# Stick-breaking attention: the suffix-sum matmuls over softplus move from fp32 operands to split high and low f32r operands

A Trainium2 kernel in raw Bass, reviewed for correctness before it was run.

## The reference

~~~python
import math
import jax, jax.numpy as jnp
from jax import lax
import numpy as np
D_MODEL = 2048
BATCH = 1
SEQ = 256
DEPTH = 1
CHUNK = 64
Q_BLOCK = 128
HEAD_DIM = 128
SB_HEADS = 8
DN_HEADS = 8
SB_WIDTH = SB_HEADS * HEAD_DIM
DN_WIDTH = DN_HEADS * HEAD_DIM
MIX_WIDTH = SB_WIDTH + DN_WIDTH
SHORT_CONV = 4
FFN_CONV = 3
D_FF = 5632
IN_COLS = 3 * SB_WIDTH + 4 * DN_WIDTH + 2 * DN_HEADS
EPS = 1e-6
kernel_name = "sb_gdn_hybrid_convffn_block"
def rmsnorm(x, gain):
    xf = x.astype(jnp.float32)
    y = xf * lax.rsqrt(jnp.mean(xf * xf, axis=-1, keepdims=True) + EPS)
    return (y * gain.astype(jnp.float32)).astype(x.dtype)
def l2norm(x):
    xf = x.astype(jnp.float32)
    return xf * lax.rsqrt(jnp.sum(xf * xf, axis=-1, keepdims=True) + EPS)
def causal_dwconv(x, w):
    K = w.shape[0]
    T = x.shape[1]
    xp = jnp.pad(x, ((0, 0), (K - 1, 0), (0, 0)))
    out = xp[:, 0:T] * w[0]
    for j in range(1, K):
        out = out + xp[:, j:j + T] * w[j]
    return out
def _heads(t, n):
    B, T, _ = t.shape
    return t.reshape(B, T, n, HEAD_DIM).transpose(0, 2, 1, 3)
def stick_breaking_attention(q, k, v):
    B, H, T, Dh = q.shape
    scale = Dh ** -0.5
    outs = []
    for blk in range(T // Q_BLOCK):
        q0 = blk * Q_BLOCK
        kend = q0 + Q_BLOCK
        z = jnp.einsum('bhqd,bhkd->bhqk', q[:, :, q0:kend], k[:, :, :kend]).astype(jnp.float32) * scale
        t_idx = q0 + jnp.arange(Q_BLOCK)[:, None]
        s_idx = jnp.arange(kend)[None, :]
        valid = s_idx < t_idx
        log_beta = jax.nn.log_sigmoid(z)
        log_1m = jnp.where(valid, jax.nn.log_sigmoid(-z), 0.0)
        later = lax.cumsum(log_1m, axis=3, reverse=True) - log_1m
        att = jnp.where(valid, jnp.exp(log_beta + later), 0.0)
        outs.append(jnp.einsum('bhqk,bhkd->bhqd', att.astype(v.dtype), v[:, :, :kend]))
    return jnp.concatenate(outs, axis=2)
def gated_delta_rule(q, k, v, g, beta):
    out_dtype = v.dtype
    B, H, T, Dk = q.shape
    Dv = v.shape[-1]
    C = CHUNK
    N = T // C
    q = q.astype(jnp.float32) * (Dk ** -0.5)
    k = k.astype(jnp.float32)
    v = v.astype(jnp.float32)
    beta = beta.astype(jnp.float32)
    q = q.reshape(B, H, N, C, Dk)
    k = k.reshape(B, H, N, C, Dk)
    v = v.reshape(B, H, N, C, Dv)
    beta = beta.reshape(B, H, N, C)
    g = jnp.cumsum(g.astype(jnp.float32).reshape(B, H, N, C), axis=-1)
    causal = jnp.tril(jnp.ones((C, C), dtype=bool))
    strict = jnp.tril(jnp.ones((C, C), dtype=bool), k=-1)
    diff = g[..., :, None] - g[..., None, :]
    decay = jnp.where(causal, jnp.exp(jnp.where(causal, diff, 0.0)), 0.0)
    k_beta = k * beta[..., None]
    v_beta = v * beta[..., None]
    L = jnp.where(strict, jnp.einsum('bhncd,bhnmd->bhncm', k_beta, k) * decay, 0.0)
    eye = jnp.eye(C, dtype=jnp.float32)
    T_mat = lax.linalg.triangular_solve(eye + L, jnp.broadcast_to(eye, L.shape),
                                        left_side=True, lower=True, unit_diagonal=True)
    u = jnp.einsum('bhncm,bhnmd->bhncd', T_mat, v_beta)
    w = jnp.einsum('bhncm,bhnmd->bhncd', T_mat, k_beta * jnp.exp(g)[..., None])
    qk_intra = jnp.where(causal, jnp.einsum('bhncd,bhnmd->bhncm', q, k) * decay, 0.0)
    g_last = g[..., -1]
    k_to_end = k * jnp.exp(g_last[..., None] - g)[..., None]
    q_decay = q * jnp.exp(g)[..., None]
    def step(S, xs):
        u_i, w_i, qa_i, qd_i, kt_i, gl_i = xs
        v_new = u_i - jnp.einsum('bhcd,bhde->bhce', w_i, S)
        o = jnp.einsum('bhcd,bhde->bhce', qd_i, S) + jnp.einsum('bhcm,bhme->bhce', qa_i, v_new)
        S = S * jnp.exp(gl_i)[..., None, None] + jnp.einsum('bhcd,bhce->bhde', kt_i, v_new)
        return S, o
    to_scan = lambda t: jnp.moveaxis(t, 2, 0)
    xs = (to_scan(u), to_scan(w), to_scan(qk_intra), to_scan(q_decay), to_scan(k_to_end),
          jnp.moveaxis(g_last, 2, 0))
    S0 = jnp.zeros((B, H, Dk, Dv), dtype=jnp.float32)
    _, o = lax.scan(step, S0, xs)
    o = jnp.moveaxis(o, 0, 2).reshape(B, H, T, Dv)
    return o.astype(out_dtype)
def token_mixer(xn, w_in, sb_out_gain, dn_conv_w, dn_a_log, dn_dt_bias, dn_out_gain, w_out):
    B, T, _ = xn.shape
    proj = jnp.einsum('btd,dc->btc', xn, w_in)
    sizes = (SB_WIDTH, SB_WIDTH, SB_WIDTH, 3 * DN_WIDTH, DN_WIDTH, DN_HEADS, DN_HEADS)
    offs = np.cumsum(sizes)[:-1].tolist()
    sb_q, sb_k, sb_v, dn_qkv, dn_z, dn_b, dn_a = jnp.split(proj, offs, axis=-1)
    o_sb = stick_breaking_attention(_heads(sb_q, SB_HEADS), _heads(sb_k, SB_HEADS), _heads(sb_v, SB_HEADS))
    o_sb = rmsnorm(o_sb.transpose(0, 2, 1, 3), sb_out_gain).reshape(B, T, SB_WIDTH)
    dn_qkv = jax.nn.silu(causal_dwconv(dn_qkv, dn_conv_w))
    dq, dk, dv = jnp.split(dn_qkv, 3, axis=-1)
    q = l2norm(_heads(dq, DN_HEADS))
    k = l2norm(_heads(dk, DN_HEADS))
    v = _heads(dv, DN_HEADS)
    beta = jax.nn.sigmoid(dn_b.astype(jnp.float32)).transpose(0, 2, 1)
    g = -(jnp.exp(dn_a_log.astype(jnp.float32)) *
          jax.nn.softplus(dn_a.astype(jnp.float32) + dn_dt_bias.astype(jnp.float32))).transpose(0, 2, 1)
    o_dn = gated_delta_rule(q, k, v, g, beta).transpose(0, 2, 1, 3)
    o_dn = rmsnorm(o_dn, dn_out_gain) * jax.nn.silu(dn_z.reshape(B, T, DN_HEADS, HEAD_DIM))
    o_dn = o_dn.reshape(B, T, DN_WIDTH).astype(xn.dtype)
    mix = jnp.concatenate([o_sb.astype(xn.dtype), o_dn], axis=-1)
    return jnp.einsum('btc,cd->btd', mix, w_out)
def conv_ffn(xn, w_up, ffn_conv_w, ffn_conv_b, w_down):
    h = jnp.einsum('btd,df->btf', xn, w_up)
    h = causal_dwconv(h, ffn_conv_w) + ffn_conv_b
    gate, val = jnp.split(h, 2, axis=-1)
    return jnp.einsum('btf,fd->btd', jax.nn.gelu(gate, approximate=True) * val, w_down)
def setup_inputs(seed: int = 0) -> dict:
    key = jax.random.key(seed)
    ks = jax.random.split(key, 20)
    f32 = jnp.float32
    nrm = lambda k, shape, s: jax.random.normal(k, shape, f32) * s
    gain = lambda k, shape: 1.0 + 0.05 * jax.random.normal(k, shape, f32)
    dt = jnp.exp(jax.random.uniform(ks[5], (DEPTH, DN_HEADS), f32, math.log(1e-3), math.log(1e-1)))
    return {
        "x": jax.random.normal(ks[0], (BATCH, SEQ, D_MODEL), f32),
        "w_in": nrm(ks[1], (DEPTH, D_MODEL, IN_COLS), D_MODEL ** -0.5),
        "sb_out_gain": gain(ks[2], (DEPTH, HEAD_DIM)),
        "dn_conv_w": nrm(ks[3], (DEPTH, SHORT_CONV, 3 * DN_WIDTH), SHORT_CONV ** -0.5),
        "dn_a_log": jnp.log(jax.random.uniform(ks[4], (DEPTH, DN_HEADS), f32, 1.0, 16.0)),
        "dn_dt_bias": dt + jnp.log(-jnp.expm1(-dt)),
        "dn_out_gain": gain(ks[6], (DEPTH, HEAD_DIM)),
        "w_out": nrm(ks[7], (DEPTH, MIX_WIDTH, D_MODEL), MIX_WIDTH ** -0.5),
        "ln_mix_pre": gain(ks[8], (DEPTH, D_MODEL)),
        "ln_mix_post": gain(ks[9], (DEPTH, D_MODEL)),
        "w_up": nrm(ks[10], (DEPTH, D_MODEL, 2 * D_FF), D_MODEL ** -0.5),
        "ffn_conv_w": nrm(ks[11], (DEPTH, FFN_CONV, 2 * D_FF), FFN_CONV ** -0.5),
        "ffn_conv_b": nrm(ks[12], (DEPTH, 2 * D_FF), 0.01),
        "w_down": nrm(ks[13], (DEPTH, D_FF, D_MODEL), D_FF ** -0.5),
        "ln_ffn_pre": gain(ks[14], (DEPTH, D_MODEL)),
        "ln_ffn_post": gain(ks[15], (DEPTH, D_MODEL)),
    }
def reference(x, w_in, sb_out_gain, dn_conv_w, dn_a_log, dn_dt_bias, dn_out_gain, w_out,
              ln_mix_pre, ln_mix_post, w_up, ffn_conv_w, ffn_conv_b, w_down, ln_ffn_pre, ln_ffn_post):
    h = x
    for l in range(DEPTH):
        m = token_mixer(rmsnorm(h, ln_mix_pre[l]), w_in[l], sb_out_gain[l], dn_conv_w[l],
                        dn_a_log[l], dn_dt_bias[l], dn_out_gain[l], w_out[l])
        h = h + rmsnorm(m, ln_mix_post[l])
        f = conv_ffn(rmsnorm(h, ln_ffn_pre[l]), w_up[l], ffn_conv_w[l], ffn_conv_b[l], w_down[l])
        h = h + rmsnorm(f, ln_ffn_post[l])
    return h
_drawn_inputs = setup_inputs
def setup_inputs(seed=0):
    import zlib
    import numpy as np
    out = dict(_drawn_inputs(seed))
    spreads = {}
    factors = {'dn_out_gain': 2.669, 'ffn_conv_b': 7.09}
    for name, (base, spread) in spreads.items():
        noise = np.random.default_rng([zlib.crc32(name.encode()), seed]).standard_normal(out[name].shape)
        drawn = base * np.exp(spread * noise) if base else spread * noise
        out[name] = __import__('jax').numpy.asarray(drawn.astype(out[name].dtype))
    for name, factor in factors.items():
        out[name] = (out[name] * factor).astype(out[name].dtype)
    return out
~~~

## The kernel before

This version passed the check below.

Parts that the change does not touch are left out, as marked.

~~~python
from contextlib import ExitStack
import numpy as np
import concourse.bass as bass
from concourse import mybir
P = 128
T = 256
D = 2048
KT = D // P
DFF = 5632
FT = DFF // P
HEADS = 8
NJ = T // P
EPS = 1e-6
QSCALE = float(P) ** -0.5
GROUP = 4
CHUNK_K = 4
CHUNK = 2048
RAW = 4
PIECE = CHUNK // 4
RING = 8
AHEAD = 6
FIRST_WARM = 4
HIDDEN_AT = [3, 4, 6, 8]
BATCHES = 2
BH = HEADS // BATCHES
FEAT_GROUPS = 10
IN_GROUPS = 14
OUT_GROUPS = 4
SKIPPED = 4 * (IN_GROUPS - FEAT_GROUPS + OUT_GROUPS)
UP_STEPS = FT // GROUP
IN_CHUNKS = IN_GROUPS * 4
OUT_CHUNKS = OUT_GROUPS * 4
UP_CHUNKS = UP_STEPS * 8
NB = D // 512
DOWN_CHUNKS = NB * FT // 4
CHUNKS = IN_CHUNKS + OUT_CHUNKS + UP_CHUNKS + DOWN_CHUNKS
BASE = 16
LEVELS = 3
MASKED = 1.0e4
NBLK = P // BASE
UNITS = BH * NJ
ALL_UNITS = HEADS * NJ
GROUP_TILE = [8, 0, 16, 12, 4, 20, 32, 36, 40, 44]
CONV_GROUPS = 6
SILU_PLACE = [28, 44, 58, 76, 92, 115]
CONV_AT = [(3, 5, 7, 10)] + [(1, 3, 5, 7)] * 2 + [(1, 4, 7, 10)] * 2 + [(1, 3, 5, 8)]
# ... lines 47 to 50 left out
PLACE = {"ba": 10, "stat": 15, "ba_turn": 17, "scale": 16, "gate": 20, "gcum": 25, "grow": 28}
for _b, _l in enumerate((37, 104)):
    for _g in range(2):
        PLACE["kt", _b, _g] = _l + _g
        PLACE["kk", _b, _g] = _l + 2 + _g
        PLACE["low", _b, _g] = _l + 4 + _g
        PLACE["qk", _b, _g] = _l + 13 + _g
        PLACE["qa", _b, _g] = _l + 14 + _g
        PLACE["qt", _b, _g] = _l + 17 + _g
        PLACE["vt", _b, _g] = _l + 23 + _g
        PLACE["spread", _b, _g] = _l + 32 + _g
    PLACE["store", _b] = _l + 6
    PLACE["k_root", _b] = _l + 22
    for _i in range(BASE):
        PLACE["row", _b, _i] = _l + 17 + _i
    for _i in range(LEVELS):
        PLACE["x", _b, _i] = _l + (39, 47, 52)[_i]
        PLACE["y", _b, _i] = _l + (43, 49, 55)[_i]
    for _name, _n in (("z0", 57), ("s", 59), ("o0", 59), ("ks", 61), ("qs", 61), ("z1", 63), ("o1", 65), ("rs", 67)):
        PLACE[_name, _b] = _l + _n
PLACE["dm", 0], PLACE["dm", 1] = 34, 92
PLACE["dexp", 0], PLACE["dexp", 1] = 40, 96
PLACE["osq"] = 111
SB_PLACE = 174
for _r, (_s, _c, _a, _o) in enumerate(((174, 10, 19, 24), (200, 9, 14, 19))):
    for _i in range(BH):
        PLACE["z", BH * _r + _i] = _s + _i // 2
        PLACE["sp", BH * _r + _i] = _s + 2 + _i
        PLACE["c", BH * _r + _i] = _s + _c + _i // 2
        PLACE["av", BH * _r + _i] = _s + _a + _i // 2
        PLACE["ot", BH * _r + _i] = _s + _o + _i // 2
    PLACE["ln", _r] = _s + 4
    PLACE["norm", _r] = _s + _a + 2
PLACE["zmix", 0] = 217
PLACE["zturn", 0] = 221
def hybrid_block_kernel(nc, x, x_tok, wts, w_ba, pre_gains, post_gains, head_gains, dn_conv, dn_gate, ffn_cw, ffn_cb,
                        out):
    f32 = mybir.dt.float32
    f32r = mybir.dt.float32r
    ALU = mybir.AluOpType
    ACT = mybir.ActivationFunctionType
    ctx = ExitStack()
    with ctx:
        def sb(name, shape, dt=f32):
            return ctx.enter_context(nc.sbuf_tensor(name, shape, dt))
        def sem(name):
            return ctx.enter_context(nc.semaphore(name))
# ... lines 98 to 117 left out
        halfs = [half[:, i, :] for i in range(4)]
        base = (nc.sbuf_base + 63) // 64 * 64
        xhl = nc.alloc_sbuf_tensor_at("xhl", [P, KT, 2, T], f32r, offset=base)
        down = nc.alloc_sbuf_tensor_at("down", [P, NJ, D], f32, offset=base)
        down_gain = nc.alloc_sbuf_tensor_at("down_gain", [P, D], f32, offset=base + NJ * D * 4)
        down_sq = nc.alloc_sbuf_tensor_at("down_sq", [P, 4, 512], f32, offset=base + (NJ + 1) * D * 4)
        base += KT * 2 * T * 4
        room = (nc.sbuf_usable_end - base) // 4
        arena = nc.alloc_sbuf_tensor_at("arena", [P, room], f32, offset=base)
        act = nc.alloc_sbuf_tensor_at("ffn_act", [P, FT, 2, T], f32r, offset=base)
        mix = nc.alloc_sbuf_tensor_at("mix_hl", [P, KT, 2, T], f32r, offset=base)
        used = [0]
        def cut(n):
# ... lines 131 to 134 left out
        proj = cut(56 * T).rearrange("p (n t) -> p n t", t=T)
        a0 = 56 * T
        ltri = cut(UNITS * P).rearrange("p (u n) -> p u n", n=P)
        turned_at = used[0]
# ... lines 139 to 168 left out
        xsq = arena[:, 40 * T:40 * T + D]
        xdiag = arena[:, a0:a0 + T].rearrange("p (j c) -> p j c", j=NJ)
        xcopy = arena[:, a0 + T:a0 + T + NJ * D].rearrange("p (j d) -> p j d", j=NJ)
        wba = arena[:, 48 * T:48 * T + KT * 16].rearrange("p (k n) -> p k n", n=16)
        wba_hl = nc.alloc_sbuf_tensor_at("wba_hl", [P, KT, 2, 16], f32r, offset=base + 4 * 49 * T)
        out_gain = arena[:, 48 * T:56 * T]
        mixo = arena[:, 32 * T:48 * T].rearrange("p (j d) -> p j d", j=NJ)
        out_sq = arena[:, a0:a0 + 8 * 512].rearrange("p (n c) -> p n c", c=512)
        f0 = FT * 2 * T
        hsq = arena[:, a0:a0 + NJ * D].rearrange("p (j d) -> p j d", j=NJ)
        diag = arena[:, a0 + NJ * D:a0 + NJ * D + T].rearrange("p (j c) -> p j c", j=NJ)
        fhist = arena[:, f0:f0 + 4 * (T + 2)].rearrange("p (b t) -> p b t", b=4)
        f1 = f0 + 4 * (T + 2)
# ... lines 182 to 188 left out
            return col[:, name, u:u + 1]
        ps = [ctx.enter_context(nc.psum_tensor(f"bank{i}", [P, 512], f32)) for i in range(8)]
        raw_full = [sem(f"raw_full{i}") for i in range(RAW)]
        hi_ready = sem("hi_ready")
        lo_ready = sem("lo_ready")
        piece_used = sem("piece_used")
        half_ready = sem("half_ready")
        bank_free = sem("bank_free")
        out_done = sem("out_done")
        T_ = dict()
        def s(name):
            if name not in T_:
                T_[name] = sem(name)
            return T_[name]
        scratch = [nc.dram_tensor(f"base_rows{b}", (P, BH * BASE), f32, kind="Internal").ap() for b in range(BATCHES)]
        gate_rows = nc.dram_tensor("gate_rows", (ALL_UNITS, P), f32, kind="Internal").ap()
        spb = arena[:, a0:a0 + 4 * 1024].rearrange("p (b n) -> p b n", n=1024)
        SP = [spb[:, i, 0:384] for i in range(4)]
        AT = [spb[:, i, 384:768] for i in range(4)]
        SO_TOK = [spb[:, i, 768:1024] for i in range(4)]
        ZB = [ps[4], ps[5], ps[6], ps[7]]
        def flat(v):
            return v.rearrange("p u n -> p (u n)")
        state = flat(turned[:, 0:4, :])
        v_new = [flat(ltri[:, 0:4, :]), flat(ltri[:, 4:8, :])]
        def both_halves(at, i, lv):
            w = BASE << lv
            a = at + i * P
            two = arena[:, a:a + 2 * (BH * P + w)].rearrange("p (s x) -> p s x", s=2)[:, :, 0:P]
            return two.rearrange("p s (a q) -> p a s q", q=2 * w)[:, :, :, 0:w]
        def half_columns(v, lv, side):
            w = BASE << lv
            if len(v.shape) == 3:
                return v.rearrange("p u (a b r) -> p u a b r", b=2, r=w)[:, :, :, side, :]
            return v.rearrange("p (a b r) -> p a b r", b=2, r=w)[:, :, side, :]
        def block_n(b):
            return slice(8 * b, 8 * b + 8)
        def batch_dm(b):
            return dm[:, BH * b:BH * b + BH, :].rearrange("p h (j c) -> p (h j) c", j=NJ)
        def gate_rows_of(b):
            return col[:, GCUM, block_n(b)].rearrange("p (u o) -> p u o", o=1).to_broadcast([P, UNITS, P])
        def last_gate_rows(b):
            return col[:, GCUM, block_n(b)].rearrange("p (i j o) -> p i j o", j=NJ, o=1)[:, :, 1, :].to_broadcast([P, BH, P])
        block = ctx.enter_context(nc.Block())
        NX = 4
        @block.sync
        def _(sp):
            for q in range(NX):
                sp.dma_start(xfeat[:, 4 * q:4 * q + 4, :], x[:, 4 * q:4 * q + 4, :]).then_inc(s(f"x_in{q}"), 16)
                if q == 0:
                    sp.dma_start(raw[:, 0, 0:PIECE], wts[0, :, 0:PIECE]).then_inc(s("first_w"), 16)
                    sp.dma_start(raw[:, 0, PIECE:CHUNK], wts[0, :, PIECE:CHUNK]).then_inc(raw_full[0], 16)
                    continue
                sp.dma_start(raw[:, q, :], wts[q, :, :]).then_inc(raw_full[q], 16)
            sp.dma_start(xcopy, x_tok).then_inc(s("x_copy_in"), 16)
            at = [NX]
            def follow(place):
                while at[0] < min((place + 8) // 4 + RAW - 1, IN_CHUNKS):
                    c = at[0]
                    at[0] += 1
                    sp.wait_ge(lo_ready, 4 * (c + 1 - RAW))
                    sp.dma_start(raw[:, c % RAW, :], wts[c, :, :]).then_inc(raw_full[c % RAW], 16)
            follow(24)
            sp.wait_ge(s("xn_lo"), KT)
            sp.dma_start(res, x_tok).then_inc(s("x_tok_in"), 16)
            follow(PLACE["grow"])
            sp.wait_ge(s("grow_sb"), 1)
            sp.dma_start(gate_rows, grow).then_inc(s("gate_rows_in"), 16)
            sp.wait_ge(s("gate_rows_in"), 16)
            sp.dma_start(dm.rearrange("p h t -> p (h t)"),
                         gate_rows.rearrange("(a n) t -> a (n t)", a=1).to_broadcast([P, HEADS * T])
                         ).then_inc(s("dm_in"), 16)
            for b in range(BATCHES):
                follow(PLACE["store", b] + 1)
                sp.wait_ge(s("low_ready"), 2 * b + 2)
                for i in range(NBLK):
                    rows_ = slice(i * BASE, (i + 1) * BASE)
                    sp.dma_start(scratch[b].rearrange("p (u i) -> p u i", i=BASE)[rows_], ltri[rows_, 0:BH, rows_]
                                 ).then_inc(s("scratch_in"), 16)
                follow(PLACE["store", b] + 5)
                sp.wait_ge(s("scratch_in"), 16 * NBLK * (b + 1))
                for jh in range(2):
                    rows_ = slice(jh * BASE // 2, (jh + 1) * BASE // 2)
                    sp.dma_start(block_l[:, rows_].rearrange("p j u i -> p (j u i)"),
                                 scratch[b].rearrange("(n j) (o x) -> n o j x", j=BASE, o=1)[:, :, rows_, :].rearrange(
                                     "n o j x -> n o (j x)").to_broadcast([NBLK, BASE, BASE * BH * BASE // 2])
                                 ).then_inc(s(f"block_in{jh}"), 16)
            follow(16 * IN_GROUPS)
            with sp.Fori(IN_CHUNKS // RAW, CHUNKS // RAW) as i:
                for slot in range(RAW):
                    sp.wait_ge(lo_ready, i * (4 * RAW) + 4 * (slot + 1 - RAW))
                    sp.dma_start(raw[:, slot, :], wts[bass.ds(i * RAW + slot, 1), :, :].rearrange("a p n -> p (a n)")
                                 ).then_inc(raw_full[slot], 16)
            for j in range(NJ):
                for c in range(NB):
                    if j == NJ - 1 and c == 1:
                        sp.wait_ge(s("y_pool"), 1)
                    else:
                        sp.wait_ge(s("y_ready"), NB * j + c + 1 - (j == NJ - 1 and c > 1))
                    sp.dma_start(out[:, j, c * 512:(c + 1) * 512], res[:, j, c * 512:(c + 1) * 512]
                                 ).then_inc(out_done, 16)
            sp.wait_ge(out_done, 16 * NJ * NB)
        @block.gpsimd
        def _(pool):
# ... lines 293 to 339 left out
            def sb_sp_mask(h):
                pool.wait_ge(s("sp_ready"), h + 1)
                for lot in (0, 2 * P):
                    v = SP[h % BH][:, lot:lot + P]
                    ins = pool.affine_select(out=v, in_=v, compare_op=ALU.is_ge, fill=0.0, base=-1,
                                             pattern=[[1, P]], channel_multiplier=-1)
                ins.then_inc(s("sp_mask"), 1)
            def sb_att_mask(h):
                pool.wait_ge(s("att_exp"), h + 1)
# ... lines 349 to 371 left out
            step(pool.affine_select(out=tri, in_=tri, compare_op=ALU.is_ge, fill=0.0, base=0,
                                    pattern=[[-1, P]], channel_multiplier=1))
            pool.memset(neg1, -1.0).then_inc(s("tri_ready"), 1)
            follow(SB_PLACE - 1)
            for h in range(BH):
# ... lines 377 to 389 left out
            UG = (IN_CHUNKS + OUT_CHUNKS) // 4
# ... lines 391 to 395 left out
            def act_lo(i):
                for q in range(GROUP):
                    pool.wait_ge(s("act_hi"), i * 4 + (q + 1))
                    k = slice(i * 4 + q, i * 4 + q + 1) if isinstance(i, int) else bass.ds(i * 4 + q, 1)
                    pool.tensor_tensor(act[:, k, 1, :].rearrange("p a t -> p (a t)"), prod[:, q % 2, :],
                                       act[:, k, 0, :].rearrange("p a t -> p (a t)").bitcast(f32),
                                       ALU.subtract).then_inc(s("act_lo"), 1)
            up_scale(UG)
            with pool.Fori(0, UP_STEPS - 1) as i:
# ... lines 405 to 413 left out
        def _(act_e):
# ... lines 415 to 423 left out
            def halves(n, j, b, used):
                act_e.wait_ge(piece_used, used)
                act_e.wait_ge(bank_free, n + 1)
                nc.scalar.activation(halfs[j % 4], ps[b][:, T:2 * T], ACT.Copy).then_inc(half_ready, 1)
            def group_halves(g, j, skipped):
                halves(g * 4 + (j - skipped), j, j, g * 16 + (RING + 12 + j + 1))
# ... lines 430 to 501 left out
            act_e.wait_ge(s("wba_in"), 16)
            nc.scalar.activation(wba_hl[:, :, 0, :], wba[:, :, :], ACT.Copy).then_inc(s("wba_hi"), 1)
            follow(7)
            act_e.wait_ge(s("x_copy_in"), 16)
# ... lines 506 to 541 left out
            for b in range(BATCHES):
# ... lines 543 to 575 left out
                for g in range(2):
# ... lines 577 to 580 left out
                    for r in range(4):
                        u = 4 * g + r
                        h, j = h0 + u // 2, u % 2
                        ins = nc.scalar.activation(proj[:, 16 + h, j * P:(j + 1) * P], ps[6 + g][:, r * P:(r + 1) * P],
                                                   ACT.Copy, scale=c_(KC if j else KN, 8 * b + u))
                    ins.then_inc(s("vt_sb"), 1)
                def scaled_columns(dst, bank, name, j, done):
                    for i in range(BH):
                        cs = slice(i * P, (i + 1) * P)
                        ins = nc.scalar.activation(dst(i), bank[:, cs], ACT.Copy, scale=c_(name, 8 * b + 2 * i + j))
                    ins.then_inc(s(done), 1)
                follow(PLACE["z0", b])
# ... lines 593 to 595 left out
                act_e.wait_ge(s("s_mm"), b + 1)
                nc.scalar.activation(state, ps[5][:, :], ACT.Copy).then_inc(s("s_sb"), 1)
                follow(PLACE["o0", b] + 1)
                act_e.wait_ge(s("o0_mm"), b + 1)
                halves_of = otok[b].rearrange("p (i j) n -> p i j n", j=NJ)
                nc.scalar.activation(halves_of[:, :, 0, :], ps[4].rearrange("p (i n) -> p i n", n=P), ACT.Copy
                                     ).then_inc(s("o0_sb"), 1)
                follow(PLACE["qs", b])
                act_e.wait_ge(s("qs_mm"), b + 1)
                scaled_columns(lambda i: otok[b][:, 2 * i + 1, :], ps[7], EG, 1, "qs_sb")
                if b == 0:
                    decay(1)
                follow(PLACE["z1", b])
                act_e.wait_ge(s("z1_mm"), b + 1)
                nc.scalar.activation(v_new[1], ps[5][:, :], ACT.Copy).then_inc(s("v1_sb"), 1)
            follow(PLACE["o1", 1] + 1)
            act_e.wait_ge(s("o0_sb"), BATCHES)
            act_e.wait_ge(s("o1_sb"), BATCHES)
            out_squares_of(1)
            follow(PLACE["rs", 1] + 1)
            act_e.wait_ge(s("o_inv"), 1)
            nc.scalar.activation(col[:, RS, :], col[:, RS, :], ACT.Sqrt).then_inc(s("o_root"), 1)
            def sb_exp(h):
                act_e.wait_ge(s("z_mm"), h + 1)
                if h >= BH:
                    act_e.wait_ge(s("c_mm"), h - BH + 1)
                step(nc.scalar.activation(SP[h % BH], ZB[h % BH][:, 0:384], ACT.Abs))
                nc.scalar.activation(SP[h % BH], SP[h % BH], ACT.Exp, scale=-1.0).then_inc(s("sb_e"), 1)
            def sb_ln(h):
                act_e.wait_ge(s("sb_e"), h + 1)
                nc.scalar.activation(SP[h % BH], SP[h % BH], ACT.Ln, bias=1.0).then_inc(s("ln_ready"), 1)
            def sb_att(h):
                act_e.wait_ge(s("c_mm"), h + 1)
                if h >= BH:
                    act_e.wait_ge(s("av_mm"), h - BH + 1)
                nc.scalar.activation(AT[h % BH], ZB[h % BH][:, 0:384], ACT.Exp).then_inc(s("att_exp"), 1)
            def sb_square(h):
                act_e.wait_ge(s("av_mm"), h + 1)
                for j in range(NJ):
                    ins = nc.scalar.activation(squares[:, 2 * (h % BH) + j, :], ZB[h % BH][:, j * P:(j + 1) * P], ACT.Square,
                                               accum_out=c_(SO, 2 * h + j))
                ins.then_inc(s("so_sq"), 1)
            def sb_hi(h):
                follow(PLACE["ot", h] + 1)
                act_e.wait_ge(s("ot_mm"), h + 1)
                nc.scalar.activation(mix[:, 4 + h, 0, :], ZB[h % BH][:, T:2 * T], ACT.Copy).then_inc(s("sb_hi"), 1)
            def z_hi(b, g):
                act_e.wait_ge(s("zturn_mm"), 2 * b + g + 1)
                slot = (12 if b else 0) + 2 * g
                nc.scalar.activation(mix[:, slot:slot + 2, 0, :],
                                     ps[2 * b + g].rearrange("p (i t) -> p i t", t=T), ACT.Copy).then_inc(s("z_hi"), 1)
            for r in range(BATCHES):
                heads = range(BH * r, BH * r + BH)
                for h in heads:
                    follow(PLACE["sp", h] - 1)
                    sb_exp(h)
                follow(PLACE["ln", r])
                for h in heads:
                    sb_ln(h)
                for h in heads:
                    follow(PLACE["c", h] + 1)
                    sb_att(h)
                for h in heads:
                    follow(PLACE["av", h] + 1)
                    sb_square(h)
                follow(PLACE["norm", r] + 1)
                act_e.wait_ge(s("so_inv"), r + 1)
                nc.scalar.activation(col[:, SO, block_n(r)], col[:, SO, block_n(r)], ACT.Sqrt).then_inc(s("so_root"), 1)
                for h in heads:
                    sb_hi(h)
            follow(PLACE["zturn", 0] + 1)
            for g in range(2):
                z_hi(0, g)
            act_e.wait_ge(s("av_mm"), HEADS)
            act_e.dma_start(out_gain, post_gains[0, :, :]).then_inc(s("out_gain_in"), 16)
            follow(16 * IN_GROUPS)
            UG = IN_GROUPS + OUT_GROUPS
            def out_squares(c, tokens):
                for j in tokens:
                    if j == 0:
                        act_e.wait_ge(s("tok_mm"), IN_GROUPS - FEAT_GROUPS + c + 1)
# ... lines 677 to 685 left out
            def first_hi(j):
                for i in range(2):
                    act_e.wait_ge(s("ht_mm" if j else "first_mm"), i + 1)
                    for kk in range(2):
                        k = 2 * i + kk
                        nc.scalar.activation(xhl[:, k, 0, j * P:(j + 1) * P],
                                             ps[4 + i][:, (2 * kk + j) * P:(2 * kk + j + 1) * P], ACT.Copy,
                                             scale=gains[:, 1, k:k + 1]).then_inc(s("hn_hi" if j else "first_hi"), 1)
            for c in range(NB):
# ... lines 695 to 735 left out
            UC = IN_CHUNKS + OUT_CHUNKS
# ... lines 737 to 741 left out
            def act_hi(i, q):
                act_e.wait_ge(s("prod_ready"), i * 4 + (q + 5))
                nc.scalar.activation(act[:, bass.ds(i * 4 + q, 1), 0, :].rearrange("p a t -> p (a t)"),
                                     prod[:, q % 2, :], ACT.Copy).then_inc(s("act_hi"), 1)
            def with_work(g, work):
                slots(g, 0, 6)
# ... lines 748 to 761 left out
            DC = UC + UP_CHUNKS
# ... lines 763 to 796 left out
            v = down[:, NJ - 1, 512:1024]
            nc.scalar.activation(v, v, ACT.Copy, scale=stat[:, 2, NJ - 1:NJ]).then_inc(s("y_scaled"), 1)
        @block.vector
        def _(dve):
            V = nc.vector
# ... lines 802 to 806 left out
            def split(g, i):
                slot, quarter = (i // 4) % RAW, i % 4
                dve.wait_ge(hi_ready, g * 16 + (i + 1))
                V.tensor_tensor(w_lo[:, i % RING, :], raw[:, slot, quarter * PIECE:(quarter + 1) * PIECE],
                                w_hi[:, i % RING, :].bitcast(f32), ALU.subtract).then_inc(lo_ready, 1)
            def added(n_, j, b, out_):
                dve.wait_ge(half_ready, n_ + 1)
# ... lines 814 to 839 left out
            def input_lo(q, part=range(4)):
                for k in (4 * q + kk for kk in part):
                    dve.wait_ge(s("xn_hi"), k + 1)
                    V.scalar_tensor_tensor(xhl[:, k, 1, :], xfeat[:, k, :], gains[:, 0, k:k + 1],
                                           xhl[:, k, 0, :].bitcast(f32), ALU.mult, ALU.subtract).then_inc(s("xn_lo"), 1)
            input_lo(0, range(2))
            split(0, 0)
# ... lines 847 to 903 left out
            step(V.tensor_copy(col[:, GCUM, :], ps[6][:, 0:16]))
            V.tensor_tensor(col[:, KE, :], ps[6][:, 16:32], col[:, GCUM, :], ALU.subtract).then_inc(s("ke_arg"), 1)
            follow(PLACE["grow"])
            dve.wait_ge(s("grow_mm"), 1)
            V.tensor_copy(grow, ps[6][0:ALL_UNITS, 2 * P:3 * P]).then_inc(s("grow_sb"), 1)
            def gate_difference(b):
# ... lines 910 to 912 left out
                step(V.tensor_tensor(dm1[b], d.rearrange("p (i j) c -> p i j c", j=NJ)[:, :, 1, :], last_gate_rows(b),
                                     ALU.subtract))
                V.tensor_tensor(d, d, gate_rows_of(b), ALU.subtract).then_inc(s("ddiff"), 1)
            gate_difference(0)
            for b in range(BATCHES):
# ... lines 918 to 978 left out
                for lv in range(LEVELS):
# ... lines 980 to 982 left out
                    V.tensor_tensor(xb, ps[4].rearrange("p (u n) -> p u n", n=P),
                                    checker[:, lv:lv + 1, :].to_broadcast([P, BH, P]), ALU.mult).then_inc(s("x_sb"), 1)
                    follow(PLACE["y", b, lv])
                    dve.wait_ge(s("y_mm"), LEVELS * b + lv + 1)
# ... lines 987 to 1009 left out
                                            ALU.mult, ALU.mult))
                for i in range(BH):
                    v = proj[:, 16 + h0 + i, P:T]
                    ins = V.scalar_tensor_tensor(v, ps[6][:, i * P:(i + 1) * P], c_(NEG_CEG, 8 * b + 2 * i + 1), v,
                                                 ALU.mult, ALU.add)
                ins.then_inc(s("rhs1"), 1)
                follow(PLACE["o1", b])
                dve.wait_ge(s("qs_sb"), b + 1)
                dve.wait_ge(s("o1_mm"), b + 1)
                v = otok[b].rearrange("p (i j) n -> p i j n", j=NJ)[:, :, 1, :]
                V.tensor_tensor(v, v, ps[6].rearrange("p (i n) -> p i n", n=P), ALU.add).then_inc(s("o1_sb"), 1)
            step(V.tensor_scalar(col[:, QQ, :], col[:, QQ, :], EPS * P, EPS * EPS * P, ALU.mult, ALU.add))
            follow(PLACE["rs", 1])
            dve.wait_ge(s("o_sq"), BATCHES)
            step(V.scalar_tensor_tensor(col[:, RS, :], col[:, OO, :], 1.0 / P, col[:, QQ, :], ALU.mult, ALU.add))
            V.reciprocal(col[:, RS, :], col[:, RS, :]).then_inc(s("o_inv"), 1)
            def sb_softplus(h):
                follow(PLACE["sp", h] + 3)
                dve.wait_ge(s("ln_ready"), h + 1)
                V.scalar_tensor_tensor(SP[h % BH], ZB[h % BH][:, 0:384], 0.0, SP[h % BH], ALU.max, ALU.add
                                       ).then_inc(s("sp_ready"), 1)
            def z_mix(b):
                dve.wait_ge(s("z_gain"), 2 * b + 2)
                dve.wait_ge(s("o_root"), 1)
                for u in range(UNITS):
                    h, j = BH * b + u // 2, u % 2
                    ins = V.scalar_tensor_tensor(otok[b][:, u, :], otok[b][:, u, :], c_(RS, 8 * b + u),
                                                 ztok[:, j, h * P:(h + 1) * P], ALU.mult, ALU.mult)
                    if u % 4 == 3:
                        ins.then_inc(s("z_mix"), 1)
            def z_lo(b, g):
                dve.wait_ge(s("z_hi"), 2 * b + g + 1)
                slot = (12 if b else 0) + 2 * g
                V.tensor_tensor(mix[:, slot:slot + 2, 1, :], ps[2 * b + g].rearrange("p (i t) -> p i t", t=T),
                                mix[:, slot:slot + 2, 0, :].bitcast(f32), ALU.subtract).then_inc(s("z_lo"), 1)
            for r in range(BATCHES):
                heads = range(BH * r, BH * r + BH)
                bn = block_n(r)
                for h in heads:
                    sb_softplus(h)
                follow(PLACE["norm", r])
                dve.wait_ge(s("so_sq"), BH * (r + 1))
                step(V.tensor_scalar(col[:, SO, bn], col[:, SO, bn], 1.0 / P, EPS, ALU.mult, ALU.add))
                V.reciprocal(col[:, SO, bn], col[:, SO, bn]).then_inc(s("so_inv"), 1)
                dve.wait_ge(s("so_root"), r + 1)
                dve.wait_ge(s("small_in"), 32)
                for h in heads:
                    for j in range(NJ):
                        js = slice(j * P, (j + 1) * P)
                        ins = V.scalar_tensor_tensor(SO_TOK[h % BH][:, js], ZB[h % BH][:, js], c_(SO, 2 * h + j),
                                                     hgains[:, 0, :], ALU.mult, ALU.mult)
                    ins.then_inc(s("so_tok"), 1)
                if r:
                    follow(PLACE["zmix", 0])
                    z_mix(0)
                for h in heads:
                    follow(PLACE["ot", h] + 1)
                    dve.wait_ge(s("sb_hi"), h + 1)
                    V.tensor_tensor(mix[:, 4 + h, 1, :], ZB[h % BH][:, T:2 * T], mix[:, 4 + h, 0, :].bitcast(f32),
                                    ALU.subtract).then_inc(s("sb_lo"), 1)
            for g in range(2):
                follow(PLACE["zturn", 0] + 1 + g)
                z_lo(0, g)
            follow(16 * IN_GROUPS)
            UG = IN_GROUPS + OUT_GROUPS
# ... lines 1075 to 1094 left out
            def first_lo(j):
                for i in range(2):
                    dve.wait_ge(s("hn_hi" if j else "first_hi"), 2 * i + 2)
                    for kk in range(2):
                        k, t = 2 * i + kk, slice(j * P, (j + 1) * P)
                        V.scalar_tensor_tensor(xhl[:, k, 1, t], ps[4 + i][:, (2 * kk + j) * P:(2 * kk + j + 1) * P],
                                               gains[:, 1, k:k + 1], xhl[:, k, 0, t].bitcast(f32), ALU.mult, ALU.subtract
                                               ).then_inc(s("hn_lo" if j else "first_lo"), 1)
            def hidden_lo(c):
                for i in range(2):
                    dve.wait_ge(s("hn_hi"), 4 * c + 2 * i + 2)
                    for kk in range(2):
                        k = 4 * c + 2 * i + kk
                        V.scalar_tensor_tensor(xhl[:, k, 1, :], ps[4 + 2 * (c % 2) + i][:, kk * T:(kk + 1) * T],
                                               gains[:, 1, k:k + 1], xhl[:, k, 0, :].bitcast(f32), ALU.mult, ALU.subtract
                                               ).then_inc(s("hn_lo"), 1)
            dve.wait_ge(s("out_gain_in"), 16)
# ... lines 1112 to 1168 left out
            UC = IN_CHUNKS + OUT_CHUNKS
# ... lines 1170 to 1213 left out
            DC = UC + UP_CHUNKS
# ... lines 1215 to 1247 left out
        def _(pe):
            M = nc.tensor.matmul
# ... lines 1250 to 1418 left out
                each_head(ps[4], lambda i: qa[:, 2 * i, :], part(v_new[0]), "o0_mm")
                follow(PLACE["ks", b])
                pe.wait_ge(s("s_sb"), b + 1)
                each_head(ps[6], lambda i: proj[:, 8 + h0 + i, P:T], part(state), "ks_mm")
                each_head(ps[7], lambda i: proj[:, h0 + i, P:T], part(state), "qs_mm")
                follow(PLACE["z1", b])
                pe.wait_ge(s("rhs1"), b + 1)
                each_head(ps[5], lambda i: turned[:, BH + i, :], lambda i: proj[:, 16 + h0 + i, P:T], "z1_mm")
                follow(PLACE["o1", b])
                pe.wait_ge(s("v1_sb"), b + 1)
                each_head(ps[6], lambda i: qa[:, 2 * i + 1, :], part(v_new[1]), "o1_mm")
            def sb_z(h):
                follow(PLACE["z", h])
                zb = ZB[h % BH]
                if h >= BH:
                    pe.wait_ge(s("sb_lo"), h - BH + 1)
                M(zb[:, 0:T], proj[:, 40 + h, 0:P], proj[:, 32 + h, :], start=True, stop=False, skip_group_check=True)
                M(zb[:, T:T + P], proj[:, 40 + h, P:T], proj[:, 32 + h, P:T], start=False, stop=True,
                  skip_group_check=True).then_inc(s("z_mm"), 1)
            def sb_c(h):
                follow(PLACE["c", h])
                zb, sp_ = ZB[h % BH], SP[h % BH]
                pe.wait_ge(s("sp_mask"), h + 1)
                M(zb[:, 0:T], tri, sp_[:, 0:T], start=False, stop=False, skip_group_check=True)
                M(zb[:, P:T], neg1, sp_[:, T:T + P], start=False, stop=False, skip_group_check=True)
                M(zb[:, T:T + P], tri, sp_[:, T:T + P], start=False, stop=True, skip_group_check=True
                  ).then_inc(s("c_mm"), 1)
            def sb_av(h):
                follow(PLACE["av", h])
                pe.wait_ge(s("att_mask"), h + 1)
                pe.wait_ge(s("tok_evac"), 4)
                zb, at_, hs = ZB[h % BH], AT[h % BH], slice(h * P, (h + 1) * P)
                M(zb[:, 0:P], at_[:, 0:P], vtok[:, 0, hs], start=True, stop=True)
                M(zb[:, P:T], at_[:, P:T], vtok[:, 0, hs], start=True, stop=False)
                M(zb[:, P:T], at_[:, T:T + P], vtok[:, 1, hs], start=False, stop=True).then_inc(s("av_mm"), 1)
            def sb_ot(h):
                follow(PLACE["ot", h])
                pe.wait_ge(s("so_tok"), h + 1)
                for j in range(NJ):
                    js = slice(j * P, (j + 1) * P)
                    last = nc.tensor.transpose(ZB[h % BH][:, T + j * P:T + (j + 1) * P], SO_TOK[h % BH][:, js], ident[:, :])
                last.then_inc(s("ot_mm"), 1)
            def z_turn(b, g):
                pe.wait_ge(s("z_mix"), 2 * b + g + 1)
                turn(lambda r: otok[b][:, 4 * g + r, :], ps[2 * b + g], "zturn_mm")
            follow(SB_PLACE)
            pe.wait_ge(s("scaled"), 4 * FEAT_GROUPS)
            pe.wait_ge(s("o0_sb"), BATCHES)
            pe.wait_ge(s("v1_sb"), BATCHES)
            pe.wait_ge(s("o1_sb"), BATCHES)
            pe.wait_ge(s("qs_sb"), BATCHES)
            for r in range(BATCHES):
                heads = range(BH * r, BH * r + BH)
                for h in heads:
                    sb_z(h)
                pe.wait_ge(s("tri_ready"), 1)
                for h in heads:
                    sb_c(h)
                for h in heads:
                    sb_av(h)
                for h in heads:
                    sb_ot(h)
            follow(PLACE["zturn", 0])
            pe.wait_ge(s("tok_evac"), 6)
            for g in range(2):
                z_turn(0, g)
            follow(16 * IN_GROUPS)
            def out_piece(c, k):
                token_piece(16 * (IN_GROUPS + c) + k, mix[:, k, :, :], (2 * c, 2 * c + 1), k == 0, k == KT - 1)
            def by_token_tile(pieces, banks, between=None):
                for j in range(NJ):
                    bank, t = ps[banks[j]], slice(j * P, (j + 1) * P)
                    for i, (p, hl) in enumerate(pieces):
                        last_ = i == len(pieces) - 1
                        if j == 0:
                            pe.wait_ge(lo_ready, p + 1)
                        M(bank[:, :], hl[:, 0, t], w_hi[:, p % RING, :], start=False, stop=False, skip_group_check=True)
                        M(bank[:, :], hl[:, 0, t], w_lo[:, p % RING, :], start=False, stop=False, skip_group_check=True)
                        ins = M(bank[:, :], hl[:, 1, t], w_hi[:, p % RING, :], start=False, stop=last_,
                                skip_group_check=True)
                        if j and i == 4 and between is not None:
                            between()
# ... lines 1501 to 1519 left out
            UC = IN_CHUNKS + OUT_CHUNKS
            UG = UC // 4
# ... lines 1522 to 1583 left out
            DC = UC + UP_CHUNKS
# ... lines 1585 to 1617 left out
def kernel(**inputs):
# ... lines 1619 to 1643 left out
    for name, v in arrays.items():
        v = _np.ascontiguousarray(v)
        feed[f"in_{name}"] = v
        args.append(nc.dram_tensor(f"in_{name}", v.shape, _mybir.dt.from_np(v.dtype), kind="ExternalInput").ap())
    out = nc.dram_tensor("out_y", (P, NJ, D), _mybir.dt.float32, kind="ExternalOutput").ap()
# ... lines 1649 to 1653 left out
~~~

## The change

The reverse cumulative sum of softplus(z) is computed on the tensor engine with a triangular matrix and an all minus-one matrix. The change replaces the fp32 operands with f32r ones: the scalar engine rounds the masked softplus into `sp_high`, and the vector engine writes the remainder over the softplus buffer as `sp_low`. Both constant matrices are copied once into `signs` as f32r. Each head then runs four f32r matmuls into the bank that already holds z, and the schedule places are moved slightly to make room for the extra steps.

~~~diff
--- before.py
+++ after.py
@@ -71,9 +71,9 @@
 PLACE["dm", 0], PLACE["dm", 1] = 34, 92
 PLACE["dexp", 0], PLACE["dexp", 1] = 40, 96
 PLACE["osq"] = 111
 SB_PLACE = 174
-for _r, (_s, _c, _a, _o) in enumerate(((174, 10, 19, 24), (200, 9, 14, 19))):
+for _r, (_s, _c, _a, _o) in enumerate(((174, 11, 19, 24), (200, 10, 15, 20))):
     for _i in range(BH):
         PLACE["z", BH * _r + _i] = _s + _i // 2
         PLACE["sp", BH * _r + _i] = _s + 2 + _i
         PLACE["c", BH * _r + _i] = _s + _c + _i // 2
@@ -206,8 +206,11 @@
         SP = [spb[:, i, 0:384] for i in range(4)]
         AT = [spb[:, i, 384:768] for i in range(4)]
         SO_TOK = [spb[:, i, 768:1024] for i in range(4)]
         ZB = [ps[4], ps[5], ps[6], ps[7]]
+        sp_low = nc.alloc_sbuf_tensor_at("sp_low", [P, BH, 1024], f32r, offset=base + 4 * a0)
+        sp_high = nc.alloc_sbuf_tensor_at("sp_high", [P, BH, 384], f32r, offset=base + 4 * 24 * T)
+        signs = nc.alloc_sbuf_tensor_at("signs", [P, 2, P], f32r, offset=base + 4 * (24 * T + BH * 384))
         def flat(v):
             return v.rearrange("p u n -> p (u n)")
         state = flat(turned[:, 0:4, :])
         v_new = [flat(ltri[:, 0:4, :]), flat(ltri[:, 4:8, :])]
@@ -623,8 +626,12 @@
                 nc.scalar.activation(SP[h % BH], SP[h % BH], ACT.Exp, scale=-1.0).then_inc(s("sb_e"), 1)
             def sb_ln(h):
                 act_e.wait_ge(s("sb_e"), h + 1)
                 nc.scalar.activation(SP[h % BH], SP[h % BH], ACT.Ln, bias=1.0).then_inc(s("ln_ready"), 1)
+            def sp_split(h):
+                follow(PLACE["sp", h] + 5)
+                act_e.wait_ge(s("sp_mask"), h + 1)
+                nc.scalar.activation(sp_high[:, h % BH, :], SP[h % BH], ACT.Copy).then_inc(s("sp_hi"), 1)
             def sb_att(h):
                 act_e.wait_ge(s("c_mm"), h + 1)
                 if h >= BH:
                     act_e.wait_ge(s("av_mm"), h - BH + 1)
@@ -651,8 +658,13 @@
                     sb_exp(h)
                 follow(PLACE["ln", r])
                 for h in heads:
                     sb_ln(h)
+                if r == 0:
+                    act_e.wait_ge(s("tri_ready"), 1)
+                    nc.scalar.activation(signs[:, :, :], checker[:, 0:2, :], ACT.Copy).then_inc(s("signs_ready"), 1)
+                for h in heads:
+                    sp_split(h)
                 for h in heads:
                     follow(PLACE["c", h] + 1)
                     sb_att(h)
                 for h in heads:
@@ -1027,8 +1039,13 @@
                 follow(PLACE["sp", h] + 3)
                 dve.wait_ge(s("ln_ready"), h + 1)
                 V.scalar_tensor_tensor(SP[h % BH], ZB[h % BH][:, 0:384], 0.0, SP[h % BH], ALU.max, ALU.add
                                        ).then_inc(s("sp_ready"), 1)
+            def sp_rest(h):
+                follow(PLACE["sp", h] + 5)
+                dve.wait_ge(s("sp_hi"), h + 1)
+                V.tensor_tensor(sp_low[:, h % BH, 0:384], SP[h % BH], sp_high[:, h % BH, :].bitcast(f32), ALU.subtract
+                                ).then_inc(s("sp_lo"), 1)
             def z_mix(b):
                 dve.wait_ge(s("z_gain"), 2 * b + 2)
                 dve.wait_ge(s("o_root"), 1)
                 for u in range(UNITS):
@@ -1046,8 +1063,12 @@
                 heads = range(BH * r, BH * r + BH)
                 bn = block_n(r)
                 for h in heads:
                     sb_softplus(h)
+                    if h % BH >= 2:
+                        sp_rest(h - 2)
+                for h in heads[2:]:
+                    sp_rest(h)
                 follow(PLACE["norm", r])
                 dve.wait_ge(s("so_sq"), BH * (r + 1))
                 step(V.tensor_scalar(col[:, SO, bn], col[:, SO, bn], 1.0 / P, EPS, ALU.mult, ALU.add))
                 V.reciprocal(col[:, SO, bn], col[:, SO, bn]).then_inc(s("so_inv"), 1)
@@ -1436,13 +1457,14 @@
                 M(zb[:, T:T + P], proj[:, 40 + h, P:T], proj[:, 32 + h, P:T], start=False, stop=True,
                   skip_group_check=True).then_inc(s("z_mm"), 1)
             def sb_c(h):
                 follow(PLACE["c", h])
-                zb, sp_ = ZB[h % BH], SP[h % BH]
-                pe.wait_ge(s("sp_mask"), h + 1)
-                M(zb[:, 0:T], tri, sp_[:, 0:T], start=False, stop=False, skip_group_check=True)
-                M(zb[:, P:T], neg1, sp_[:, T:T + P], start=False, stop=False, skip_group_check=True)
-                M(zb[:, T:T + P], tri, sp_[:, T:T + P], start=False, stop=True, skip_group_check=True
+                zb, hi, lo = ZB[h % BH], sp_high[:, h % BH, :], sp_low[:, h % BH, 0:384]
+                pe.wait_ge(s("sp_lo"), h + 1)
+                M(zb[:, 0:384], signs[:, 0, :], hi, start=False, stop=False, skip_group_check=True)
+                M(zb[:, 0:384], signs[:, 0, :], lo, start=False, stop=False, skip_group_check=True)
+                M(zb[:, P:T], signs[:, 1, :], hi[:, T:T + P], start=False, stop=False, skip_group_check=True)
+                M(zb[:, P:T], signs[:, 1, :], lo[:, T:T + P], start=False, stop=True, skip_group_check=True
                   ).then_inc(s("c_mm"), 1)
             def sb_av(h):
                 follow(PLACE["av", h])
                 pe.wait_ge(s("att_mask"), h + 1)
@@ -1470,9 +1492,9 @@
             for r in range(BATCHES):
                 heads = range(BH * r, BH * r + BH)
                 for h in heads:
                     sb_z(h)
-                pe.wait_ge(s("tri_ready"), 1)
+                pe.wait_ge(s("signs_ready"), 1)
                 for h in heads:
                     sb_c(h)
                 for h in heads:
                     sb_av(h)
~~~

## The check

The check is the build for the chip, then a run in the instruction-level simulator with its race detector on. The run must end, and the outputs must be finite and agree with the reference within bounds. The ways it can end:

A. it passes
B. a data race: two accesses to the same memory (SBUF, PSUM or DRAM) that nothing orders, a PSUM bank conflict among them
C. a semaphore race: a wait that different increments can meet, or an increment or clear that is not ordered with a wait and can change what the wait sees
D. deadlock or hang: instructions wait on each other for ever, whether the build finds the cycle, the simulator stops, or the run times out
E. NaN or inf turns up in an output or on the way
F. wrong values: finite, but they differ from the reference by more than the check allows
G. a read of memory that was never written or still holds another tile's data, or an access out of bounds
H. the build refuses the kernel: no space, an operand or instruction that the hardware rules do not allow, or a check of the builder such as low-precision accumulation
I. the chip stops the program with an error

## The review, before the run

**Softplus buffer, now also `sp_low`.** `sp_low` sits at `base + 4 * a0` with row length 1024, so `sp_low[:, i, 0:384]` is exactly `SP[i]`.
- The chain is ACT Ln, DVE softplus (`sp_ready`), Pool mask (`sp_mask`), ACT copy (`sp_hi`), DVE subtract in place (`sp_lo`), then PE.
- Each link has its wait at `h + 1`, and each semaphore rises once per head, to 8 in total.
- The in-place subtract reads and writes the same addresses in the same order, so it is safe.
- In round two, `sb_exp` overwrites SP only after `act_e.wait_ge(s("c_mm"), h - BH + 1)`, so the PE reads are finished.

**`sp_high` reuse.** ACT rewrites slot `h % BH` in round two. It has by then waited on `c_mm` in `sb_att` and `sb_exp`. `c_mm` follows `sp_lo`, so the DVE read is covered as well.

**`signs`.** ACT waits on `tri_ready` and PE on `signs_ready`. The copy takes `checker[:, 0:2, :]`, which is right only if `tri` and `neg1` are those two planes. Both are passed to matmul without slicing, so they are views already, which fits. The values 0 and -1 are exact after rounding.

**Algebra.**
- The old code applied `tri` to columns 0:256 and 256:384, and `neg1` from lot 2 into 128:256.
- The new code applies plane 0 to 0:384 at once, and plane 1 from `hi[:, T:T + P]` and `lo[:, T:T + P]` into `P:T`. The sum is the same.
- Masked entries are zero in both parts. High plus low loses little against fp32.

**PSUM.** `sb_z` opens the bank with `start=True` on 0:256, and its second matmul sets 256:384. All 384 columns therefore have their written bits set when the `start=False` matmuls arrive, and they accumulate (the Trainium skill, "PSUM — Partial Sum Buffer"). N is 384 in one 512-column bank. The Abs and max reads of the bank precede `sp_lo`.

**Deadlock.**
- DVE order is softplus 0, 1, 2, rest 0, softplus 3, rest 1, rest 2, rest 3.
- ACT's split of head 3 needs softplus 3, which needs `sp_hi` of head 0 only. There is no cycle.
- Round 0: ACT splits at places 181 to 184, DVE rests at the same places, PE sums at 185 and 186.
- Round 1: splits at 207 to 210, sums at 210 and 211, values at 215 and 216, turns at 220 and 221.
- The piece ring does not close a loop: PE runs freely up to the sum's place, and the splits lie at or before it.
- ACT now needs all four masks before its first `sb_att`. Pool must therefore mask all four softplus heads before any attention mask. Its loop is mostly elided, but it begins with `for h in range(BH)`, and PE already did all sums before any value product.

**Build.** Both matmul operands are f32r and are written as f32r by ACT or DVE, as `w_hi` and `w_lo` are. `SP` and the bitcast `sp_high` start on partition 0. Three more semaphores are a small addition.

**Least trusted place.** `sp_high` covers arena tiles 24T to 30T, and `signs` covers 30T to 31T.
- The visible map puts feature tiles at 0 to 23 and 32 to 47. The `out_gain` load, which waits for the last `av_mm`, suggests `vtok` lies at 48 to 55.
- The first visible later user of 24T to 32T is `mix` slots 12 to 15. They are written by `z_hi(1, g)` after the in-phase, so after every sum.
- If `ztok` lived there, the evacuation of group 12 near place 208 would collide with the round 1 splits at 207 to 210. That would be a race.
- The allocation lines are elided. A delta-net temporary there would be safe, because PE waits for `o1_sb`, `v1_sb` and `qs_sb` before z.
- Tiles 0 to 7 were also dead at this time, so choosing 24T suggests that this range was known to be free.

Chances: A 67%, B 14%, C 1%, D 7%, E 1%, F 6%, G 1%, H 3%, I 0%.

Forecast: A

## The result

The version deadlocked.

~~~text
DeadlockException: Deadlock detected!
simulate(): machine quiescent with 36 timeline(s) still parked — deadlock:
  core 0 I-1428: parked on SemWait { wait: SyncWait { sync_type: semaphore, id: 195, ant_name: Some("tok_mm"), wait_mode: sem_ge_imm, wait_value: Some(1), wait_reg: None }, receive_overhead_ns: 8 }
  core 0 I-1430: parked on DeviceAcquire { device: Engine { engine: Activation, component: WAIT_STAGE }, role: OTHER, parts: DeviceParts { mask: 65535, mode: 0 } }
  core 0 I-1432: parked on DeviceAcquire { device: Engine { engine: Activation, component: WAIT_STAGE }, role: OTHER, parts: DeviceParts { mask: 65535, mode: 0 } }
  core 0 I-1434: parked on DeviceAcquire { device: Engine { engine: Activation, component: WAIT_STAGE }, role: OTHER, parts: DeviceParts { mask: 65535, mode: 0 } }
  core 0 I-1436: parked on DeviceAcquire { device: Engine { engine: Activation, component: WAIT_STAGE }, role: OTHER, parts: DeviceParts { mask: 65535, mode: 0 } }
  core 0 I-1438: parked on DeviceAcquire { device: Engine { engine: Activation, component: WAIT_STAGE }, role: OTHER, parts: DeviceParts { mask: 65535, mode: 0 } }
  core 0 I-1440: parked on DeviceAcquire { device: Engine { engine: Activation, component: WAIT_STAGE }, role: OTHER, parts: DeviceParts { mask: 65535, mode: 0 } }
  core 0 I-1442: parked on DeviceAcquire { device: Engine { engine: Activation, component: WAIT_STAGE }, role: OTHER, parts: DeviceParts { mask: 65535, mode: 0 } }
  core 0 I-194: parked on SemWait { wait: SyncWait { sync_type: semaphore, id: 105, ant_name: Some("lo_ready"), wait_mode: sem_ge_imm, wait_value: Some(184), wait_reg: None }, receive_overhead_ns: 0 }
  core 0 I-3712: parked on SemWait { wait: SyncWait { sync_type: semaphore, id: 104, ant_name: Some("hi_ready"), wait_mode: sem_ge_imm, wait_value: Some(184), wait_reg: None }, receive_overhead_ns: 7 }
  core 0 I-3714: parked on DeviceAcquire { device: Engine { engine: DVE, component: WAIT_STAGE }, role: OTHER, parts: DeviceParts { mask: 65535, mode: 0 } }
  core 0 I-3716: parked on DeviceAcquire { device: Engine { engine: DVE, component: WAIT_STAGE }, role: OTHER, parts: DeviceParts { mask: 65535, mode: 0 } }
  core 0 I-3718: parked on DeviceAcquire { device: Engine { engine: DVE, component: WAIT_STAGE }, role: OTHER, parts: DeviceParts { mask: 65535, mode: 0 } }
  core 0 I-3720: parked on DeviceAcquire { device: Engine { engine: DVE, component: WAIT_STAGE }, role: OTHER, parts: DeviceParts { mask: 65535, mode: 0 } }
[cut]
~~~

## The repair

A later version passed the same check. Against the failing version:

~~~diff
--- before.py
+++ after.py
@@ -1453,18 +1453,19 @@
                 zb = ZB[h % BH]
                 if h >= BH:
                     pe.wait_ge(s("sb_lo"), h - BH + 1)
                 M(zb[:, 0:T], proj[:, 40 + h, 0:P], proj[:, 32 + h, :], start=True, stop=False, skip_group_check=True)
                 M(zb[:, T:T + P], proj[:, 40 + h, P:T], proj[:, 32 + h, P:T], start=False, stop=True,
                   skip_group_check=True).then_inc(s("z_mm"), 1)
             def sb_c(h):
                 follow(PLACE["c", h])
                 zb, hi, lo = ZB[h % BH], sp_high[:, h % BH, :], sp_low[:, h % BH, 0:384]
+                pe.wait_ge(s("signs_ready"), 1)
                 pe.wait_ge(s("sp_lo"), h + 1)
                 M(zb[:, 0:384], signs[:, 0, :], hi, start=False, stop=False, skip_group_check=True)
                 M(zb[:, 0:384], signs[:, 0, :], lo, start=False, stop=False, skip_group_check=True)
                 M(zb[:, P:T], signs[:, 1, :], hi[:, T:T + P], start=False, stop=False, skip_group_check=True)
                 M(zb[:, P:T], signs[:, 1, :], lo[:, T:T + P], start=False, stop=True, skip_group_check=True
                   ).then_inc(s("c_mm"), 1)
             def sb_av(h):
                 follow(PLACE["av", h])
                 pe.wait_ge(s("att_mask"), h + 1)
@@ -1487,19 +1488,18 @@
             pe.wait_ge(s("scaled"), 4 * FEAT_GROUPS)
             pe.wait_ge(s("o0_sb"), BATCHES)
             pe.wait_ge(s("v1_sb"), BATCHES)
             pe.wait_ge(s("o1_sb"), BATCHES)
             pe.wait_ge(s("qs_sb"), BATCHES)
             for r in range(BATCHES):
                 heads = range(BH * r, BH * r + BH)
                 for h in heads:
                     sb_z(h)
-                pe.wait_ge(s("signs_ready"), 1)
                 for h in heads:
                     sb_c(h)
                 for h in heads:
                     sb_av(h)
                 for h in heads:
                     sb_ot(h)
             follow(PLACE["zturn", 0])
             pe.wait_ge(s("tok_evac"), 6)
             for g in range(2):
~~~

## Which parts matter

Each of these was run through the same check:

- only the part of the repair at lines 1462 to 1462 (from `pe.wait_ge(s("sp_lo"), h + 1)`) of the failing version: deadlocked, as before
- only the part of the repair at lines 1496 to 1496 (from `pe.wait_ge(s("signs_ready"), 1)`) of the failing version: passed the check

## Why

**The lines.** The change turned the tensor engine's wait on `tri_ready` into `pe.wait_ge(s("signs_ready"), 1)` and left it in the same place, after the `sb_z` calls and before the first `sb_c`. The semaphore's producer moved from Pool to ACT, and to a later place in the weight stream.

**Places.** A place counts weight pieces, 16 to a group. `follow(16 * IN_GROUPS)` ends the input phase, and `out_piece` starts at piece `16 * (IN_GROUPS + c)`. So `follow(n)` on PE must issue the pieces below n. Groups 0 to 9 are feature groups. Group 10, pieces 160 to 175, is the first token group.

**PE in code order, round 0.**
- `sb_z` for heads 0 to 3 does `follow` to 174, 174, 175, 175. Pieces up to 174 are issued.
- It then waits on `signs_ready`.
- Only afterwards does `sb_c(0)` run `follow(PLACE["c", h])`, place 185. That call would issue piece 175, the last of group 10.

**ACT in code order, round 0.**
- The loop that calls `sb_exp` does `follow(PLACE["sp", h] - 1)` before each call: 175, 176, 177, 178. Then comes `follow(PLACE["ln", r])`, 178.
- Those calls also carry ACT's share of the weight stream. The message shows ACT parked on `tok_mm` at value 1.
- The printed ACT wait on `tok_mm` is `IN_GROUPS - FEAT_GROUPS + c + 1`, at least 5. Four increments therefore come from the four token groups of the input phase, and value 1 is the end of group 10.
- The `signs` copy with `signs_ready` stands after all of this.

**The cycle.** PE waits for `signs_ready`, which ACT gives only after `follow` to 178. ACT waits for the end of group 10, which PE gives only after piece 175, behind its own wait.

The other parked waits follow from this. DVE wants `hi_ready` 184, the high half of piece 183, which ACT seems to make (that line is not printed). The `lo_ready` wait of 184 matches SP's chunk 49: 4 * (49 + 1 - 4) = 184. An eight-slot ring could not take piece 183 before piece 175 is used in any case.

**Why the old wait was harmless.** Pool gave `tri_ready` before its `follow(SB_PLACE - 1)`, place 173, so it needed no piece that PE still held back.

**The repair.** Deleting the wait at line 1496 is the cure, and that part alone passed. The inserted wait at line 1462 alone deadlocked, because the early wait still stood. With the early wait gone, `follow` to 185 issues pieces 175 to 184 first. Group 10 then ends and ACT reaches the copy.

Without any PE wait on `signs_ready`, order still comes through `sp_lo`. The copy precedes `sp_split` on ACT, the split gives `sp_hi`, DVE waits for it and gives `sp_lo`, and PE waits for that. The race detector accepted this. The new wait only states the dependency directly. The cycle is removed, not hidden.

**Not settled.** PE's own parked entry is not in the printed part of the message. The bodies of `follow` on PE and ACT, and the exact ACT line that waits for `tok_mm` 1, lie in code that is not printed.

## On a chip

It would hang on a chip as well, since both waits are in the instruction streams and neither can be met. This rests on the code and on the Trainium skill's page "Debugging Trainium Hangs", which names an unsatisfiable set of semaphore waits as a cause of kernel-level hangs.

## The review in hindsight

The step that went wrong: "The piece ring does not close a loop: PE runs freely up to the sum's place, and the splits lie at or before it." PE does not run freely to 185. The changed line `pe.wait_ge(s("signs_ready"), 1)` stands after `sb_z`, at place 175, and before `follow(PLACE["c", h])`.

The review treated `signs_ready` only as data order: "ACT waits on `tri_ready` and PE on `signs_ready`." It never gave that wait a place, though it listed places for the splits, rests and sums.

The printed lines were enough to raise the alarm. `PLACE["z", 3]` is 175, and ACT's copy follows `follow(PLACE["ln", r])`, which is 178. A wait at 175 for something produced after 178 makes PE stop while ACT still has stream work to do. Group 10 ends with piece 175, at 16 * 11 = 176, just beyond the stop. That ACT waits there for `tok_mm` was not printed.

The check of the softplus, split and rest chain was sound. The worry over the elided memory at tiles 24 to 31 came to nothing.

## What to carry to other kernels

When a wait keeps its place but its producer moves to another engine, redo the deadlock check for that wait. Write down how far each engine has carried the shared stream when it reaches the wait and when it reaches the increment. If the producer must first pass a stream position that the waiter feeds only after that wait, the two block each other. Here the wait belonged after the `follow` that feeds the stream, directly before the first use. After moving a wait, check again that its producer needs nothing that the waiter feeds later still.
